# A change to a kernel

A Trainium2 kernel in raw Bass. Each change is traced through the code before it is run; then its result is given, and at the end why.

## The inputs

From the reference program:

~~~python
D_MODEL = 1024
BATCH = 1
SEQ = 256
DEPTH = 1
MIX = D_MODEL // 2
GM_CHUNK = 128
GM_GROUPS = 4
GM_GW = MIX // GM_GROUPS
CONV_WIDTH = 4
LRU_BLOCKS = 8
LRU_BW = MIX // LRU_BLOCKS
LRU_C = 8.0
N_HEADS = 8
HEAD_DIM = MIX // N_HEADS
N_KV = 2
HPG = N_HEADS // N_KV
CMP_LEN = 32
CMP_STRIDE = 16
SLC_LEN = 64
SLC_TOPN = 8
WIN = 512
Q_BLOCK = 128
NSA_Q = N_HEADS * HEAD_DIM
NSA_KV = N_KV * HEAD_DIM
POOL_WINDOWS = (2, 4, 8, 16)
POOL_GROUPS = len(POOL_WINDOWS)
POOL_GW = MIX // POOL_GROUPS
N_BRANCH = 4
N_GROUPS = 4
EXPERTS_PER_GROUP = 4
N_EXPERTS = N_GROUPS * EXPERTS_PER_GROUP
EXPERT_TOPK = 2
D_EXPERT = D_MODEL // 2
EPS = 1e-6
NEG_INF = -1e30
FORCE_SCORE = 1e6
IN_SPLITS = (MIX, MIX, MIX, MIX, NSA_Q, 6 * NSA_KV, 3 * N_HEADS, MIX, N_BRANCH * D_MODEL)
N_IN = sum(IN_SPLITS)
_gather_bg = jax.vmap(jax.vmap(_gather_blocks))
DEPTH_2 = 2
CHUNK = 64
HEAD_DIM_2 = 64
NORM_EPS = 1e-6
D_RWKV = D_MODEL // 2
N_RWKV_HEADS = D_RWKV // HEAD_DIM_2
D_CONV = D_MODEL // 2
def setup_inputs(seed=0):
    out = dict(first_inputs(seed))
    for name, value in second_inputs(seed + 1).items():
        if name != "x":
            out[name + "_2"] = value
    return out
def setup_inputs(seed=0):
    import zlib
    import numpy as np
    out = dict(_drawn_inputs(seed))
    spreads = {}
    factors = {'gm_norm_g': 8.0,
     'gm_b': 2.703,
     'lru_ba': 8.0,
     'lru_bx': 8.0,
     'cmp_pe': 8.0,
     'pool_scale': 2.914,
     'router_b_expert': 4.842,
     'a_lnx_g_2': 4.844,
     'a_lnx_b_2': 3.607,
     'b_ln_g_2': 3.477,
     'b_ln_b_2': 3.665,
     'c_q_norm_g_2': 7.591,
     'c_k_norm_g_2': 8.0,
     'router_b_group': 8.0}
    for name, (base, spread) in spreads.items():
        noise = np.random.default_rng([zlib.crc32(name.encode()), seed]).standard_normal(out[name].shape)
        drawn = base * np.exp(spread * noise) if base else spread * noise
        out[name] = jnp.asarray(drawn.astype(out[name].dtype))
    for name, factor in factors.items():
        out[name] = (out[name] * factor).astype(out[name].dtype)
    return out
~~~

## The kernel

This version passes the check below. Parts that the changes do not touch are left out, as marked.

~~~python
import numpy as np
import concourse.bass as bass
from concourse import mybir
from contextlib import ExitStack
FP32 = mybir.dt.float32
BF16 = mybir.dt.bfloat16
F32R = mybir.dt.float32r
ACT = mybir.ActivationFunctionType
ALU = mybir.AluOpType
AX = mybir.AxisListType
P = 128
D = 1024
T = 256
KD = D // P
# ... lines 15 to 17 left out
UNIT = 2048
# ... lines 19 to 21 left out
RING = 6
# ... lines 23 to 25 left out
N_HEADS, N_TYPES = 8, 3
N_CMP = 15
N_FOX = 16
# ... lines 29 to 108 left out
def pack(parts, given):
    out = np.zeros((P, sum(w for _, w in parts)), np.float32)
    table, _ = offsets(parts)
# ... lines 112 to 122 left out
def lay_out(a):
# ... lines 124 to 160 left out
    two = lambda v: np.concatenate([v, v]).reshape(P, 1)
# ... lines 162 to 173 left out
def build(nc, x_t, stream, small_1, cmp_w1, small_2, consts, out):
    n_units = stream.shape[0]
    assert n_units % RING == 0
    with ExitStack() as ctx:
# ... lines 178 to 180 left out
        def S(name):
            if name not in sems:
                sems[name] = ctx.enter_context(nc.semaphore("s_" + name))
            return sems[name]
        ring = sb("ring", [P, RING, UNIT])
# ... lines 186 to 188 left out
        X = sb("X", [P, KD, T])
        H = sb("H", [P, KD, T])
        SQ = sb("SQ", [P, KD, T])
        rstd = sb("rstd", [P, T])
# ... lines 193 to 203 left out
        bank = [ctx.enter_context(nc.psum_tensor(f"bank{n}", [P, 512], FP32)) for n in range(8)]
        def C(name, *dims):
            a, w = OFF_C[name]
            return con[:, a:a + w]
# ... lines 208 to 213 left out
        def tiles(ap, n):
            return ap.rearrange("p (m t) -> p m t", m=n)
# ... lines 216 to 223 left out
        cut = Carve(arena, ARENA)
# ... lines 225 to 228 left out
        mg = tiles(cut(4 * KD * T), 4 * KD)
        after_mg = cut.at
# ... lines 231 to 237 stand in the diff
        cw1_flat = cut(2 * 32 * HD)
# ... lines 239 to 245 stand in the diff
        late = arena[:, after_mg - 16 * T:after_mg]
# ... lines 247 to 249 left out
        v_c = cut(2 * HD)
# ... lines 251 to 260 stand in the diff
        gsum, rt_w2 = route[:, 56:64], route[:, 286:288]
        cut = Carve(arena, ARENA)
        kkt, qt, kh, bh = (tiles(cut(MT * T), MT) for _ in range(4))
        bon, gup = (tiles(cut(MT * T), MT) for _ in range(2))
# ... lines 265 to 271 left out
        cut = Carve(arena, ARENA, phase)
# ... lines 273 to 283 left out
        cut = Carve(arena, ARENA)
        fq = tiles(cut(2 * KD * T), 2 * KD)
        f_sq, f_rs = (tiles(cut(2 * 2 * T), 2) for _ in range(2))
        f_v = tiles(cut(TT * D), TT)
# ... lines 288 to 294 stand in the diff
            return tiny[:, at:at + width]
# ... lines 296 to 303 left out
        GROUPS = (["u0", "u1", "v0", "v1", "ga0", "ga1", "re0", "re1", "q0", "q1", "kvc", "ks", "vs", "kw", "vw",
                   "g24", "xd0", "xd1"] + [f"mg{n}" for n in range(16)])
        GI = {name: n for n, name in enumerate(GROUPS)}
        PARTS = ["ks", "kw", "g24"]
        FULL, unit = {}, 0
# ... lines 309 to 322 left out
        N_SLOTS = N_HEADS * N_TYPES
# ... lines 324 to 330 left out
        for name in GI:
            if FULL[name][0] in ("ab", "c"):
                FULL[name] = ("unit_used", D_UNITS[FULL[name][0]] + FULL[name][1])
        STEP0, SPLIT0 = {"moe": 0}, {"moe": 0}
        for n in range(4):
            STEP0[f"ffn{n}"] = MOE_STEPS + n * FFN_STEPS
# ... lines 337 to 345 stand in the diff
        def split_order(name, steps, eng, split, use):
            def trip(used, first, static, i=None, half=None):
                split(first, static, i)
                use(used, static % 2, half)
# ... lines 350 to 359 left out
            use(steps - 1, (steps - 1) % 2)
# ... lines 361 to 370 stand in the diff
            sp.dma_start(X[:, :, :], x_t.rearrange("(k p) t -> p k t", p=P)).then_inc(S("x"), 16)
            def load(s, unit):
                sp.dma_start(ring[:, s, :], unit.rearrange("a p n -> (a p) n")).then_inc(S(f"unit{s}"), 16)
# ... lines 374 to 380 left out
            with sp.Fori(0, n_units // RING - 1) as i:
                for s in range(RING):
                    sp.wait_ge(S("unit_used"), i * RING + s + 1)
                    load(s, stream[bass.ds(i * RING + (RING + s), 1), :, :])
            sp.wait_ge(S("out"), 1)
            sp.dma_start(out.rearrange("(k p) t -> p k t", p=P), X[:, :, :]).then_inc(S("stored"), 16)
            sp.wait_ge(S("stored"), 16)
        @block.gpsimd
        def _(pool):
            chain = [0]
            def link(ins):
                chain[0] += 1
                ins.then_inc(S("pool_chain"), 1)
                pool.wait_ge(S("pool_chain"), chain[0])
# ... lines 395 to 399 left out
            pool.wait_ge(S("proj_free"), GI["xd1"] + 1)
            link(pool.tensor_tensor(win_a[:, :, 1:16 + T], xd[:, :, 1:16 + T], xd[:, :, 0:15 + T], ALU.add))
            src, dst = win_a, win_b
            for m, w in enumerate(WINDOWS):
                if m < MT - 1:
                    link(pool.tensor_tensor(dst[:, m + 1:, w:16 + T], src[:, m + 1:, w:16 + T],
                                            src[:, m + 1:, 0:16 + T - w], ALU.add))
                first = C("pool_n").rearrange("p (m t) -> p m t", m=4)[:, m, :]
                link(pool.tensor_tensor(first_cols[:, m, :], src[:, m, 16:32], first, ALU.mult))
                link(pool.tensor_scalar(src[:, m, 16:16 + T], src[:, m, 16:16 + T], 1.0 / w, None, ALU.mult))
                link(pool.tensor_copy(src[:, m, 16:32], first_cols[:, m, :]))
# ... lines 411 to 417 stand in the diff
                b = h % 2
# ... lines 419 to 421 left out
                m = C("mask3")
# ... lines 423 to 426 left out
        def _(act):
            chain = [0]
            def link(ins):
                chain[0] += 1
# ... lines 431 to 437 stand in the diff
                src = bank[5 + n % 2][:, 0:dst.free_size()]
                if len(dst.shape) == 3:
                    src = tiles(src, dst.shape[1])
                act.activation(dst, src, func, scale=scale).then_inc(S("proj_free"), 1)
            def root_mean(name, scale=1.0 / D, eps=0, width=T):
# ... lines 443 to 468 left out
            act.wait_ge(S("proj_free"), GI["v1"] + 1)
            for t in range(TT):
                link(act.activation(tiles(v_junk, 2)[:, t, :], v1[:, t, :], ACT.Square, accum_out=v_ss[:, t:t + 1]))
            act.wait_ge(S("con"), 16)
            act.activation(v_rstd, v_ss, ACT.Sqrt, bias=C("eps")[:, 0:1], scale=1.0 / MIX).then_inc(S("v_sums"), 1)
# ... lines 474 to 487 stand in the diff
                act.wait_ge(S("pt_full"), n + 1)
                if n >= 2:
# ... lines 490 to 496 stand in the diff
                if j == 1:
                    act.wait_ge(S("side_full"), SI["hid"] + 1)
                    act.activation(hid_c[:, :, 0:N_CMP], tiles(bank[7][:, 0:32], 2)[:, :, 0:N_CMP], gelu).then_inc(S("side_free"), 1)
                if j == 2:
                    act.wait_ge(S("lam_abs"), 1)
                    act.activation(lam_z, lam_t, ACT.Exp, scale=-1.0).then_inc(S("lam_z"), 1)
                    act.wait_ge(S("lam_u"), 1)
                    act.activation(lam_l, lam_t, ACT.Ln).then_inc(S("lam_l"), 1)
                if j in (7, 8, 9, 10):
                    name, dst, bias = (("wa0", th_r, hb_a), ("wa1", th_r, hb_a), ("wx0", th_i, hb_x),
                                       ("wx1", th_i, hb_x))[j - 7]
                    act.wait_ge(S("side_full"), SI[name] + 1)
                    for t in range(2):
                        m = 2 * (j % 2 == 0) + t
                        ins = act.activation(dst[:, m, :], bank[7][:, t * T:(t + 1) * T], ACT.Tanh,
                                             bias=bias[:, m:m + 1], scale=0.5)
                    ins.then_inc(S("side_free"), 1)
                if j in (11, 12):
                    name = f"po{j - 11}"
                    act.wait_ge(S("side_full"), SI[name] + 1)
                    for t in range(2):
                        m = 2 * (j - 11) + t
                        ins = act.activation(yd[:, m, :], bank[7][:, t * T:(t + 1) * T], ACT.Copy,
                                             scale=P1("pool_s")[:, m:m + 1])
                    ins.then_inc(S("side_free"), 1)
                if j == 13:
                    act.wait_ge(S("log_a"), 1)
                    act.activation(th_i[:, :, :], th_r[:, :, :], ACT.Tanh).then_inc(S("tanh_l"), 1)
                    act.activation(th_r[:, :, :], th_r[:, :, :], ACT.Exp).then_inc(S("decay"), 1)
                if j == 15:
                    act.wait_ge(S("e_ok"), 1)
                    act.activation(e_b[:, :, :], e_b[:, :, :], ACT.Sqrt).then_inc(S("e_root"), 1)
# ... lines 529 to 536 stand in the diff
                lap = 16 * (unit // RING + 1)
                act.wait_ge(S(f"unit{unit % RING}"), lap if i is None else i * 16 + lap)
                act.wait_ge(S("unit_used"), n + (D_UNITS[name] - SPLIT + 1))
                act.activation(w_hi[:, unit % SPLIT, :], ring[:, unit % RING, :], ACT.Copy).then_inc(S("w_hi"), 1)
# ... lines 541 to 543 left out
            def h_rounded(n):
                for k in range(KD):
                    act.wait_ge(S("normed"), n * KD + k + 1)
                    act.activation(h_hi[:, k, :], H[:, k, :], ACT.Copy).then_inc(S("h_hi"), 1)
# ... lines 548 to 554 left out
            act.activation(gsum, gsum, ACT.Exp).then_inc(S("rt_e"), 1)
            act.wait_ge(S("rt_2"), 1)
            act.activation(rt_w2, rt_w2, ACT.Exp).then_inc(S("rt_e"), 1)
            def silu_steps(name, steps):
                u0 = D_UNITS[name]
                def use(s, parity, half=None):
                    act.wait_ge(S("unit_used"), u0 + 2 if isinstance(s, int) and s == 0 else s * 3 + (u0 + 1))
                    act.activation(sil[parity], tiles(bank[4 + 2 * parity][:, :], 2), ACT.Silu)\
                       .then_inc(S("silu_done"), 1)
                split_order(name, steps, act, lambda n, static, i=None: split(name, n, static, i), use)
            silu_steps("moe", MOE_STEPS)
            act.wait_ge(S("out_1"), 1)
# ... lines 567 to 583 stand in the diff
                h_rounded(3 + (first - 3) // 2)
                silu_steps(f"ffn{n}", FFN_STEPS)
# ... lines 586 to 596 left out
            act.activation(pp[0:HD, 12, :], pp[0:HD, 12, :], ACT.Tanh).then_inc(S("lora_in"), 1)
            act.activation(pp[:, 13, :], pp[:, 13, :], ACT.Tanh, scale=0.5).then_inc(S("lora_in"), 1)
# ... lines 599 to 602 left out
            for m in range(MT):
                act.activation(lw[:, m, :], bank[m // 2][:, (m % 2) * T:(m % 2 + 1) * T], ACT.Tanh,
                               bias=hd_base[:, m:m + 1], scale=0.5).then_inc(S("lora_out"), 1)
            for m in range(MT):
                act.activation(rate[:, m, :], bank[2 + m // 2][:, (m % 2) * T:(m % 2 + 1) * T], ACT.Tanh,
                               bias=hi_base[:, m:m + 1], scale=0.5).then_inc(S("lora_out"), 1)
            for n in range(2, 6):
                evac(f"ab{n}", pr[:, 2 * n:2 * n + 2, 1:1 + T], ACT.Copy)
            for n in range(2):
                act.wait_ge(S("side_full"), SI[f"gu{n}"] + 1)
                act.activation(gup[:, 2 * n:2 * n + 2, :], tiles(bank[7][:, :], 2), ACT.Copy).then_inc(S("side_free"), 1)
# ... lines 614 to 618 left out
            act.activation(e_p[:, :, :], e_p[:, :, :], ACT.Exp).then_inc(S("exps"), 1)
            act.activation(e_n[:, :, :], cum_l[:, :, :], ACT.Exp, scale=-1.0).then_inc(S("exps"), 1)
            act.wait_ge(S("kk_used"), 1)
            act.activation(e_l[:, :, :], cum_l[:, :, :], ACT.Exp).then_inc(S("exps"), 1)
# ... lines 623 to 647 left out
            act.activation(ctmp[:, :, :], cacc[:, :, :], ACT.Square).then_inc(S("ln_sq"), 1)
            root_mean("ln2", scale=1.0 / MIX, eps=2)
            act.wait_ge(S("ln_scaled"), 1)
            for m in range(MT):
                act.activation(H[:, MT + m, :], cacc[:, m, :], ACT.Silu, bias=P2("ln_b")[:, m:m + 1],
                               scale=P2("ln_g")[:, m:m + 1]).then_inc(S("y_conv"), 1)
            act.wait_ge(S("unit_used"), D_UNITS["ab_out"] + 1)
# ... lines 655 to 665 left out
            for n in range(8):
                act.wait_ge(S(FULL[f"c{n}"][0]), FULL[f"c{n}"][1])
                if n >= 2:
                    act.wait_ge(S("side_full"), SI[f"hs{n - 2}"] + 1)
                act.activation(f_sq[:, n % 2, :], bank[5 + GI[f"c{n}"] % 2][:, :], ACT.Square).then_inc(S("f_sq"), 1)
# ... lines 671 to 677 left out
            act.activation(fe[0:N_FOX, :], fa[0:N_FOX, :], ACT.Exp, scale=-1.0).then_inc(S("f_exp"), 1)
            act.wait_ge(S("f_one"), 1)
            act.activation(fl[0:N_FOX, :], fa[0:N_FOX, :], ACT.Ln).then_inc(S("f_log"), 1)
            for n in range(8):
                act.wait_ge(S("side_full"), SI[f"cb{n}"] + 1)
                act.activation(f_cum[:, 2 * n:2 * n + 2, :], tiles(bank[7][:, :], 2), ACT.Copy).then_inc(S("side_free"), 1)
            def fox_slot(n):
# ... lines 685 to 703 stand in the diff
            ffn(3, 13)
        @block.vector
        def _(dve):
            chain = [0]
            def link(ins):
                chain[0] += 1
                ins.then_inc(S("dve_chain"), 1)
                dve.wait_ge(S("dve_chain"), chain[0])
            def h_left(nth):
                for half in range(2):
                    ks = slice(4 * half, 4 * half + 4)
                    dve.wait_ge(S("h_hi"), nth * KD + 4 * half + 4)
# ... lines 716 to 725 left out
            def norm(n, side, gain, dst):
                dve.wait_ge(S("side_free"), SI[side] + 1)
                link(dve.reciprocal(rstd[:, :], rstd[:, :]))
                for k in range(KD):
                    dve.scalar_tensor_tensor(dst[:, k, :], X[:, k, :], gain[:, k:k + 1], rstd[:, :], ALU.mult,
                                             ALU.mult).then_inc(S("normed"), 1)
# ... lines 732 to 796 left out
            def soft_2(n):
                b, h, kind = n % 2, n // 3, n % 3
                dve.wait_ge(S("exp_done"), 2 * (n + 1))
                inv = inv_sum[:, 2 * b:2 * b + 2]
                link(dve.reciprocal(inv, row_sum[:, 2 * b:2 * b + 2]))
                link(dve.tensor_tensor(inv, inv, gates3[:, :, 3 * h + kind], ALU.mult))
                for t in range(TT):
                    i = inv[:, t:t + 1]
                    if kind == 0:
                        w = p_cmp[:, t * P:t * P + N_CMP]
# ... lines 807 to 813 stand in the diff
                link(dve.tensor_scalar(xc[:, m, :], rec[:, m, 0:T], w[:, m:m + 1], P1("conv_b")[:, m:m + 1],
# ... lines 815 to 848 left out
            def recur_3():
                dve.wait_ge(S("e_root"), 1)
                link(dve.scalar_tensor_tensor(xc[:, :, :], e_b[:, :, :], 0.5, xc[:, :, :], ALU.mult, ALU.mult))
                for m in range(MT):
# ... lines 853 to 859 stand in the diff
                    compressed()
                    lam_1()
                if j == 3:
                    lam_2()
                if 3 <= j <= 6:
                    conv(j - 3)
                if j == 12:
                    recur_1()
                if j == 14:
                    recur_2()
                if j == 15:
                    recur_3()
            def run_slot(n):
                if n < N_SLOTS:
# ... lines 874 to 881 stand in the diff
            for n in range(4):
                for half in range(2):
                    unit = 2 * n + half
                    dve.wait_ge(S("unit_used"), D_UNITS["branch"] + unit + 1)
                    for b in range(2):
                        d0 = 4 * half + 2 * b
                        dst = SQ if n == 0 else H
# ... lines 889 to 894 left out
            dve.tensor_scalar(H[:, :, :], SQ[:, :, :], 0.5, None, ALU.mult).then_inc(S("merged"), 1)
            def add_square(name, dst, src=None):
                for n in range(SQUARE):
                    dve.wait_ge(S("unit_used"), D_UNITS[name] + n + 1)
# ... lines 899 to 962 left out
            def hid_steps(name, steps, experts=False):
                s0 = STEP0[name]
                def use(s, parity, half=None):
                    dve.wait_ge(S("silu_done"), s + (s0 + 1))
                    up = tiles(bank[5 + 2 * parity][:, :], 2)
                    dve.tensor_tensor(hid, sil[parity], up, ALU.mult).then_inc(S("hid_32"), 1)
# ... lines 969 to 982 left out
            dve.wait_ge(S("unit_used"), D_UNITS["moe"] + 3 * MOE_STEPS)
# ... lines 984 to 987 left out
            norm(2, "norm2", P1("nf"), X)
            def add_normed(n, gain_index, half):
                gain = P2("n")[:, gain_index * KD:(gain_index + 1) * KD]
                if half:
                    link(dve.tensor_scalar(half_gain, gain, 0.5, None, ALU.mult))
# ... lines 993 to 1004 stand in the diff
                pre_norm(first, 6 * layer + place)
# ... lines 1006 to 1010 left out
            dve.wait_ge(S("normed"), 3 * KD)
# ... lines 1012 to 1015 left out
            def shift(n):
                dve.wait_ge(S("proj_free"), GI[f"ab{n}"] + 1)
                two = slice(2 * n, 2 * n + 2)
# ... lines 1019 to 1084 left out
            def conv_taps(count):
                for k in range(taps_done[0], min(taps_done[0] + count, CONV_B)):
                    for m in range(MT):
                        w = P2("conv_w")[:, MT * k + m:MT * k + m + 1]
                        src = glu[:, m, k:k + T]
# ... lines 1090 to 1177 left out
            def head_norm(n):
                dve.wait_ge(S("side_free"), SI[f"hs{n}"] + 1)
                link(dve.reciprocal(f_rs[:, n % 2, :], f_rs[:, n % 2, :]))
                gain = qg8 if n < 4 else P2("kg")
# ... lines 1182 to 1207 left out
            def fox_slot(n):
                if n < N_FOX:
# ... lines 1210 to 1214 left out
                    dve.tensor_tensor(fat_s[:, b, :], bank[b][:, 0:384], f_mc[:, b, :], ALU.add).then_inc(S("fsc_free"), 1)
# ... lines 1216 to 1220 left out
                if 1 <= n <= N_FOX:
                    b = (n - 1) % 2
                    dve.wait_ge(S("fexp_done"), 2 * n)
# ... lines 1224 to 1240 stand in the diff
            dve.tensor_copy(half_gain, half_gain).then_inc(S("out"), 1)
        @block.tensor
        def _(pe):
            def unit_ready(n, count=None):
                pe.wait_ge(S(f"unit{n % RING}"), 16 * (n // RING + 1) if count is None else count)
                return ring[:, n % RING, :].rearrange("p (k n) -> p k n", k=KD)
            def side_begin(name):
                if SI[name]:
                    pe.wait_ge(S("side_free"), SI[name])
# ... lines 1250 to 1257 stand in the diff
                n = GI[name]
                if n >= 2:
                    pe.wait_ge(S("proj_free"), n - 1)
                return bank[5 + n % 2]
            def project(ps, weights, src=H):
                for k in range(KD):
                    ins = pe.matmul(ps, weights(k), src[:, k, :], start=(k == 0), stop=(k == KD - 1))
                return ins
            def project_tokens(ps, weights, width):
                for t in range(TT):
                    for k in range(KD):
# ... lines 1269 to 1278 stand in the diff
            for name in ("u0", "u1", "v0", "v1", "ga0", "ga1", "re0", "re1", "q0", "q1", "kvc"):
                ps, w = group_begin(name), unit_ready(FULL[name][1] - 1)
                if name[0] == "v":
                    project_tokens(ps, lambda k: w[:, k, :], UC).then_inc(S("unit_used"), 1)
                else:
                    unit_channels(ps, w)
            for k_name, v_name in (("ks", "vs"), ("kw", "vw")):
# ... lines 1286 to 1292 left out
                project_tokens(ps, lambda k: w[:, k, P:2 * P], P).then_inc(S("unit_used"), 1)
            pe.wait_ge(S("sm1"), 16)
            w_gate = P1("w_gate").rearrange("p (k n) -> p k n", k=KD)
            project_tokens(group_begin("g24"), lambda k: w_gate[:, k, :], 24).then_inc(S("part_full"), 1)
# ... lines 1297 to 1332 left out
            def pairs(name, w, src, ready, count):
                ps = side_begin(name)
                pe.wait_ge(S(ready), count)
                for t in range(2):
# ... lines 1337 to 1343 stand in the diff
                    compress_hidden()
                if j == 3:
                    compress_out()
                if j in (7, 8):
                    pairs(f"wa{j - 7}", wa, xc, "xc", MT)
                if j in (9, 10):
# ... lines 1350 to 1356 stand in the diff
                ps = bank[n % 2]
# ... lines 1358 to 1369 left out
            def turn(n):
                pe.wait_ge(S("p_ok"), n + 1)
# ... lines 1372 to 1378 stand in the diff
            def values(n):
                h, kind = n // 3, n % 3
                g, pair = h // 4, h // 2
                pe.wait_ge(S("pt_free"), n + 1)
                if n % 6 == 0 and pair >= 2:
                    pe.wait_ge(S("o_free"), pair - 1)
                o = bank[4][HD * (h % 2):HD * (h % 2) + HD, (pair % 2) * T:(pair % 2) * T + T]
                w = att_t[:, n % 2, :]
                if kind == 0:
                    ins = pe.matmul(o, v_c[:, g * HD:(g + 1) * HD], w[:, 0:T], start=True, stop=False)
                else:
                    v = vn[:, kind - 1, :].rearrange("p (t d) -> p t d", t=TT)[:, :, g * HD:(g + 1) * HD]
                    pe.matmul(o, v[:, 0, :], w[:, 0:T], start=False, stop=False)
                    ins = pe.matmul(o[:, P:T], v[:, 1, :], w[:, T:T + P], start=False, stop=(kind == 2))
                ins.then_inc(S("pv_done"), 1)
# ... lines 1394 to 1403 stand in the diff
                pe.wait_ge(S(ready[n][0]), ready[n][1])
                if n == 3:
                    pe.wait_ge(S("side_free"), SI["po1"] + 1)
                src = y
                for half in range(2):
# ... lines 1409 to 1418 left out
                    ins.then_inc(S("unit_used"), 1)
            def square(name, src, ready, count):
                pe.wait_ge(S(ready), count)
                for n in range(SQUARE):
# ... lines 1423 to 1425 left out
                    ins.then_inc(S("unit_used"), 1)
# ... lines 1427 to 1429 left out
            pe.wait_ge(S("normed"), 2 * KD)
            w_route = P1("w_route").rearrange("p (k n) -> p k n", k=KD)
            project_tokens(bank[7], lambda k: w_route[:, k, :], 20).then_inc(S("side_full"), 1)
            def gated(name, steps, last_side, nth):
# ... lines 1434 to 1437 left out
                def halves(ps, w, x_hi, x_lo, terms, first, h_ready=False):
# ... lines 1439 to 1502 left out
            def pre_norm(n):
                norm_sums(n, f"n{n}")
                pe.wait_ge(S("normed"), (3 + (n - 3) // 2 + 1) * KD)
# ... lines 1506 to 1511 left out
            def ab_unit(n):
                unit_channels(group_begin(f"ab{n}"), unit_ready(FULL[f"ab{n}"][1] - 1))
# ... lines 1514 to 1520 stand in the diff
                for m in range(MT):
                    ins = pe.matmul(bank[2 * half + m // 2][:, (m % 2) * T:(m % 2 + 1) * T],
# ... lines 1523 to 1535 left out
            def head_sums(name, src, ready, count):
                ps = side_begin(name)
                pe.wait_ge(S(ready), count)
                pe.matmul(ps[:, :], C("head1"), src, start=True, stop=True).then_inc(S("side_full"), 1)
# ... lines 1540 to 1665 left out
            project(ps[0:N_FOX, 0:T], lambda k: w_f[:, k, :]).then_inc(S("side_full"), 1)
            for n in range(8, 12):
                ps, w = group_begin(f"c{n}"), unit_ready(FULL[f"c{n}"][1] - 1)
                project_tokens(ps, lambda k: w[:, k, :], UC).then_inc(S("unit_used"), 1)
            pe.wait_ge(S("f_cum"), 1)
            for n in range(8):
                ps = side_begin(f"cb{n}")
                for c in range(2):
                    h = 2 * n + c
                    pick = C("ident")[0:N_FOX, h:h + 1].to_broadcast([N_FOX, P])
                    ins = pe.matmul(ps[:, c * T:(c + 1) * T], pick, fc[0:N_FOX, :], start=True, stop=True)
# ... lines 1677 to 1683 stand in the diff
                    if n >= 2:
                        pe.wait_ge(S("fsc_free"), n - 1)
                    for t in range(TT):
# ... lines 1687 to 1703 stand in the diff
                    o = bank[4][HD * (h % 2):HD * (h % 2) + HD, (pair % 2) * T:(pair % 2) * T + T]
# ... lines 1705 to 1712 stand in the diff
INPUTS = ["x_t", "stream", "small_1", "cmp_w1", "small_2", "consts"]
# ... lines 1714 to 1727 left out
~~~

## The check

Each version is built for the chip and then run in the instruction-level simulator with its race detector on. The run must end, and the outputs must be finite and agree with the reference within bounds. A version can fail by a data race, a semaphore race, a deadlock, NaN or inf, wrong values, a read of memory that it has not written, or a refusal by the build. The simulator fills memory that was never written with NaN and refuses most reads of bytes that still belong to an earlier tile.

## Change 1, to the kernel above

~~~diff
--- before.py
+++ after.py
@@ -231,7 +231,8 @@
         q1 = tiles(cut(MT * T), MT)
         xd = tiles(cut(MT * (16 + T)), MT)
         rec = tiles(cut(MT * 260), MT)
-        kvc = tiles(cut(2 * T), 2)
+        kvc_flat = cut(2 * T)
+        kvc = tiles(kvc_flat, 2)
         kd = tiles(cut(4 * T), 4)
         vn = tiles(cut(2 * TT * P), 2)
         v1 = tiles(cut(TT * MIX), TT)
@@ -239,7 +240,8 @@
         cw1 = cw1_flat.rearrange("p (c l e) -> p c l e", c=2, l=32)
         xc, th_r, th_i, e_b = (tiles(cw1_flat[:, n * 1024:(n + 1) * 1024], MT) for n in range(4))
         att_sp = cut(4 * 384)
-        att_s, att_p = tiles(att_sp[:, 0:768], 2), tiles(att_sp[:, 768:1536], 2)
+        att_s = tiles(att_sp[:, 0:768], 2)
+        att_p = [att_sp[:, 768:1152], att_sp[:, 1152:1536], kvc_flat[:, 0:384]]
         att_t = tiles(cut(2 * 384), 2)
         p_cmp = cut(2 * P)
         kpe = att_sp[:, 0:2 * 32 * 16].rearrange("p (c l n) -> p c l n", c=2, l=32)
@@ -251,10 +253,10 @@
         gates3 = tiles(cut(TT * 24), TT)
         v_junk = SQ[:, 4:8, :].rearrange("p k t -> p (k t)")
         first_cols = tiles(cut(4 * 16), 4)
-        junk = cut(T)
         cut = Carve(gated_32, GATED_32)
         sil = [tiles(cut(2 * T), 2) for _ in range(2)]
         hid = tiles(cut(2 * T), 2)
+        scratch = (sil[0], sil[1])
         comb_all = tiles(cut(N_EXP * T), N_EXP)
         route = cut(512)
         route_pick = tiles(route[:, 112:144], 2)
@@ -288,7 +290,8 @@
         f_gate = tiles(cut(KD * T), KD)
         f_cum = tiles(cut(N_FOX * T), N_FOX)
         f_mc = tiles(cut(2 * 384), 2)
-        fat_s, fat_p, fat_t = (tiles(cut(2 * 384), 2) for _ in range(3))
+        fat_s, fat_t = (tiles(cut(2 * 384), 2) for _ in range(2))
+        fat_p = tiles(cut(3 * 384), 3)
         f_o = tiles(cut(KD * T), KD)
         fz, fa, fe, fl, fc, fm = (cut(T) for _ in range(6))
         def small(at, width):
@@ -337,9 +340,9 @@
             SPLIT0[f"ffn{n}"] = 3 * STEP0[f"ffn{n}"]
         SQ0 = {"w_out": 0, "ab_out": SQUARE, "c_out": 2 * SQUARE}
         def fox_schedule(run_slot, run_gate):
-            for n in range(N_FOX + 2):
-                if n < 4:
-                    run_gate(n)
+            for n in range(N_FOX + 3):
+                if n < 8:
+                    run_gate(n // 2, n % 2)
                 run_slot(n)
         def up_count(name, s):
             return s * 3 + (D_UNITS[name] + 1)
@@ -361,10 +364,12 @@
             split(3 * steps - 1, 3 * steps - 1)
         def schedule(run_slot, run_mg):
             for j in range(16):
-                run_mg(j)
-                if j >= 3:
-                    for n in (2 * (j - 3), 2 * (j - 3) + 1):
-                        run_slot(n)
+                for half in range(2):
+                    run_mg(j, half)
+                    if j >= 3:
+                        run_slot(2 * (j - 3) + half)
+            for n in range(26, N_SLOTS + 3):
+                run_slot(n)
         block = ctx.enter_context(nc.Block())
         @block.sync
         def _(sp):
@@ -411,7 +416,7 @@
                 pool.tensor_tensor(xd[:, m, 16:16 + T], src[:, m, 16:16 + T], xd[:, m, 16:16 + T], ALU.subtract)\
                     .then_inc(S("pooled"), 1)
                 src, dst = dst, src
-            pool.wait_ge(S("added"), 1)
+            pool.wait_ge(S("added"), 4)
             link(pool.memset(pr[:, :, 0:1], 0.0))
             pool.memset(glu[:, :, 0:CONV_B - 1], 0.0).then_inc(S("zeroed_2"), 1)
             for h in range(N_FOX):
@@ -431,7 +436,9 @@
                 ins.then_inc(S("act_chain"), 1)
                 act.wait_ge(S("act_chain"), chain[0])
             def squares(n):
-                act.activation(SQ[:, :, :], X[:, :, :], ACT.Square).then_inc(S("squares"), 1)
+                for b in range(4):
+                    act.activation(SQ[:, 2 * b:2 * b + 2, :], X[:, 2 * b:2 * b + 2, :], ACT.Square)\
+                       .then_inc(S("squares"), 1)
             def evac(name, dst, func, scale=1.0):
                 n = GI[name]
                 act.wait_ge(S(FULL[name][0]), FULL[name][1])
@@ -474,14 +481,14 @@
             def exp(n):
                 act.wait_ge(S("max_ok"), n + 1)
                 b = n % 2
-                if n >= 2:
-                    act.wait_ge(S("pt_full"), n - 1)
+                if n >= 3:
+                    act.wait_ge(S("pt_full"), n - 2)
                 for t in range(TT):
                     if n % 3 == 0:
                         dst, src = p_cmp[:, t * P:t * P + N_CMP], att_s[:, b, t * 16:t * 16 + N_CMP]
                     else:
                         a, z = (0, P) if t == 0 else (P, 3 * P)
-                        dst, src = att_p[:, b, a:z], att_s[:, b, a:z]
+                        dst, src = att_p[n % 3][:, a:z], att_s[:, b, a:z]
                     act.activation(dst, src, ACT.Exp, bias=neg_max[:, 2 * b + t:2 * b + t + 1],
                                    accum_out=row_sum[:, 2 * b + t:2 * b + t + 1]).then_inc(S("exp_done"), 1)
             def weights_out(n):
@@ -490,7 +497,9 @@
                     act.wait_ge(S("pv_done"), n - 1)
                 w = 2 * P if n % 3 == 0 else 3 * P
                 act.activation(att_t[:, n % 2, 0:w], bank[2 + n % 2][:, 0:w], ACT.Copy).then_inc(S("pt_free"), 1)
-            def run_mg(j):
+            def run_mg(j, half):
+                if not half:
+                    return
                 if j == 8:
                     act.wait_ge(S("pooled"), MT)
                 evac(f"mg{j}", mg[:, 2 * j:2 * j + 2, :], ACT.Tanh, scale=0.5)
@@ -529,8 +538,8 @@
             def run_slot(n):
                 if n < N_SLOTS:
                     exp(n)
-                if 1 <= n <= N_SLOTS:
-                    weights_out(n - 1)
+                if 2 <= n < N_SLOTS + 2:
+                    weights_out(n - 2)
             schedule(run_slot, run_mg)
             def split(name, n, static, i=None):
                 unit = D_UNITS[name] + static
@@ -567,17 +576,19 @@
             squares(2)
             root_mean("norm2")
             def pre_norm(n):
-                if n > 3:
-                    act.wait_ge(S("added"), (n - 3) // 2)
-                else:
-                    act.wait_ge(S("normed"), 3 * KD)
-                squares(n)
+                for b in range(4):
+                    if n > 3:
+                        act.wait_ge(S("added"), 4 * ((n - 3) // 2 - 1) + b + 1)
+                    else:
+                        act.wait_ge(S("normed"), 2 * KD + 2 * b + 2)
+                    act.activation(SQ[:, 2 * b:2 * b + 2, :], X[:, 2 * b:2 * b + 2, :], ACT.Square)\
+                       .then_inc(S("squares"), 1)
                 root_mean(f"n{n}")
             def post_norm(n, full):
                 for b in range(4):
                     act.wait_ge(S("unit_used"), full[b])
-                    ins = act.activation(SQ[:, 2 * b:2 * b + 2, :], tiles(bank[b][:, :], 2), ACT.Square)
-                ins.then_inc(S("squares"), 1)
+                    act.activation(SQ[:, 2 * b:2 * b + 2, :], tiles(bank[b][:, :], 2), ACT.Square)\
+                       .then_inc(S("squares"), 1)
                 root_mean(f"n{n}")
             def ffn(n, first, follows=None):
                 pre_norm(first)
@@ -685,19 +696,20 @@
                 if n < N_FOX:
                     b = n % 2
                     act.wait_ge(S("fmax_ok"), n + 1)
-                    if n >= 2:
-                        act.wait_ge(S("fpt_full"), n - 1)
+                    if n >= 3:
+                        act.wait_ge(S("fpt_full"), n - 2)
                     for t, (a, z) in enumerate(((0, P), (P, 3 * P))):
-                        act.activation(fat_p[:, b, a:z], fat_s[:, b, a:z], ACT.Exp,
+                        act.activation(fat_p[:, n % 3, a:z], fat_s[:, b, a:z], ACT.Exp,
                                        bias=neg_max[:, 2 * b + t:2 * b + t + 1],
                                        accum_out=row_sum[:, 2 * b + t:2 * b + t + 1]).then_inc(S("fexp_done"), 1)
-                if 1 <= n <= N_FOX:
-                    act.wait_ge(S("fpt_full"), n)
-                    if n >= 3:
-                        act.wait_ge(S("fpv_done"), n - 2)
-                    act.activation(fat_t[:, (n - 1) % 2, :], bank[2 + (n - 1) % 2][:, 0:384], ACT.Copy)\
+                if 2 <= n < N_FOX + 2:
+                    act.wait_ge(S("fpt_full"), n - 1)
+                    if n >= 4:
+                        act.wait_ge(S("fpv_done"), n - 3)
+                    act.activation(fat_t[:, n % 2, :], bank[2 + n % 2][:, 0:384], ACT.Copy)\
                        .then_inc(S("fpt_free"), 1)
-            fox_schedule(fox_slot, lambda j: evac(f"c{12 + j}", f_gate[:, 2 * j:2 * j + 2, :], ACT.Tanh, scale=0.5))
+            fox_schedule(fox_slot, lambda j, half: half and evac(f"c{12 + j}", f_gate[:, 2 * j:2 * j + 2, :], ACT.Tanh,
+                                                                 scale=0.5))
             act.wait_ge(S("unit_used"), D_UNITS["ffn3"])
             split_first("ffn3")
             post_norm(12, squares_out("c_out"))
@@ -807,7 +819,7 @@
                         ins = dve.scalar_tensor_tensor(w, w, i, tiles(C("cmp_01"), 2)[:, t, 0:N_CMP], ALU.mult, ALU.mult)
                     else:
                         a, z = (0, P) if t == 0 else (P, 3 * P)
-                        ins = dve.tensor_scalar(att_p[:, b, a:z], att_p[:, b, a:z], i, None, ALU.mult)
+                        ins = dve.tensor_scalar(att_p[n % 3][:, a:z], att_p[n % 3][:, a:z], i, None, ALU.mult)
                 ins.then_inc(S("p_ok"), 1)
             def conv(m):
                 w = P1("conv_w")
@@ -853,7 +865,9 @@
                     ins = dve.tensor_tensor_scan(e_b[:, m, :], th_r[:, m, :], xc[:, m, :], 0.0, ALU.mult, ALU.add)
                 link(ins)
                 dve.tensor_tensor(gate[:, :, :], gate[:, :, :], e_b[:, :, :], ALU.mult).then_inc(S("y_b"), 1)
-            def run_mg(j):
+            def run_mg(j, half):
+                if not half:
+                    return
                 if j < 2:
                     gmlp(j)
                 if j == 2:
@@ -874,8 +888,8 @@
                     soft_1(n)
                 if 1 <= n <= N_SLOTS:
                     soft_2(n - 1)
-                if n >= 2 and (n - 2) % 6 == 5:
-                    p = (n - 2) // 6
+                if n >= 3 and (n - 3) % 6 == 5:
+                    p = (n - 3) // 6
                     dve.wait_ge(S("pv_done"), 6 * (p + 1))
                     dve.tensor_copy(yc[:, p, :], bank[4][:, (p % 2) * T:(p % 2) * T + T]).then_inc(S("o_free"), 1)
             schedule(run_slot, run_mg)
@@ -993,12 +1007,16 @@
                     gain = half_gain
                 dve.wait_ge(S("side_free"), SI[f"n{n}"] + 1)
                 link(dve.reciprocal(rstd[:, :], rstd[:, :]))
-                for k in range(KD):
-                    ins = dve.scalar_tensor_tensor(SQ[:, k, :], bank[k // 2][:, (k % 2) * T:(k % 2 + 1) * T],
-                                                   gain[:, k:k + 1], rstd[:, :], ALU.mult, ALU.mult)
-                link(ins)
-                dve.tensor_tensor(X[:, :, :], X[:, :, :], SQ[:, :, :], ALU.add).then_inc(S("added"), 1)
-                dve.wait_ge(S("added"), (n - 2) // 2)
+                for b in range(4):
+                    two = scratch[b % 2]
+                    for c in range(2):
+                        k = 2 * b + c
+                        ins = dve.scalar_tensor_tensor(two[:, c, :], bank[b][:, c * T:(c + 1) * T], gain[:, k:k + 1],
+                                                       rstd[:, :], ALU.mult, ALU.mult)
+                    link(ins)
+                    dve.tensor_tensor(X[:, 2 * b:2 * b + 2, :], X[:, 2 * b:2 * b + 2, :], two, ALU.add)\
+                       .then_inc(S("added"), 1)
+                dve.wait_ge(S("added"), 4 * ((n - 2) // 2))
             def pre_norm(n, gain_index):
                 norm(n, f"n{n}", P2("n")[:, gain_index * KD:(gain_index + 1) * KD], H)
             def ffn(n, first, layer, place, follows=None):
@@ -1224,17 +1242,18 @@
                     inv = inv_sum[:, 2 * b:2 * b + 2]
                     link(dve.reciprocal(inv, row_sum[:, 2 * b:2 * b + 2]))
                     link(dve.tensor_scalar(inv, inv, 0.5, None, ALU.mult))
+                    p3 = fat_p[:, (n - 1) % 3, :]
                     for t, (a, z) in enumerate(((0, P), (P, 3 * P))):
-                        ins = dve.tensor_scalar(fat_p[:, b, a:z], fat_p[:, b, a:z], inv[:, t:t + 1], None, ALU.mult)
+                        ins = dve.tensor_scalar(p3[:, a:z], p3[:, a:z], inv[:, t:t + 1], None, ALU.mult)
                     ins.then_inc(S("fp_ok"), 1)
-                if n >= 3 and n % 2 == 1:
-                    p = (n - 3) // 2
+                if n >= 4 and n % 2 == 0:
+                    p = (n - 4) // 2
                     dve.wait_ge(S("fpv_done"), 2 * (p + 1))
                     if p == 0:
                         dve.wait_ge(S("proj_free"), GI["c15"] + 1)
                     dve.scalar_tensor_tensor(f_o[:, p, :], f_gate[:, p, :], 1.0, bank[4][:, (p % 2) * T:(p % 2 + 1) * T],
                                              ALU.add, ALU.mult).then_inc(S("fo_free"), 1)
-            fox_schedule(fox_slot, lambda j: None)
+            fox_schedule(fox_slot, lambda j, half: None)
             split_first("ffn3")
             add_normed(12, 9, False)
             ffn(3, 13, 1, 4)
@@ -1250,8 +1269,9 @@
                 return bank[7]
             def norm_sums(n, name):
                 side_begin(name)
-                pe.wait_ge(S("squares"), n + 1)
                 for k in range(KD):
+                    if k % 2 == 0:
+                        pe.wait_ge(S("squares"), 4 * n + k // 2 + 1)
                     ins = pe.matmul(bank[7][:, 0:T], C("ones"), SQ[:, k, :], start=(k == 0), stop=(k == KD - 1))
                 ins.then_inc(S("side_full"), 1)
             def group_begin(name):
@@ -1269,10 +1289,17 @@
                         ins = pe.matmul(ps[:, t * width:(t + 1) * width], H[:, k, t * P:(t + 1) * P], weights(k),
                                         start=(k == 0), stop=(k == KD - 1))
                 return ins
-            def unit_channels(ps, w):
-                for c in range(2):
+            def unit_channels(ps, w, halves=(0, 1)):
+                for c in halves:
                     ins = project(ps[:, c * T:(c + 1) * T], lambda k: w[:, k, c * P:(c + 1) * P])
-                ins.then_inc(S("unit_used"), 1)
+                if c == 1:
+                    ins.then_inc(S("unit_used"), 1)
+            def half_unit(name, half):
+                n = FULL[name][1] - 1
+                if half == 0:
+                    unit_channels(group_begin(name), unit_ready(n), (0,))
+                else:
+                    unit_channels(bank[5 + GI[name] % 2], ring[:, n % RING, :].rearrange("p (k n) -> p k n", k=KD), (1,))
             pe.wait_ge(S("con"), 16)
             norm_sums(0, "norm0")
             pe.wait_ge(S("normed"), KD)
@@ -1337,7 +1364,10 @@
                     m = 2 * int(name[-1]) + t
                     ins = pe.matmul(ps[:, t * T:(t + 1) * T], w[:, m, :], src[:, m, :], start=True, stop=True)
                 ins.then_inc(S("side_full"), 1)
-            def run_mg(j):
+            def run_mg(j, half):
+                if half:
+                    half_unit(f"mg{j}", 1)
+                    return
                 if j in (1, 2):
                     gmlp(j - 1)
                 if j == 2:
@@ -1350,7 +1380,7 @@
                     pairs(f"wx{j - 9}", wx, xc, "xc", MT)
                 if j in (11, 12):
                     pairs(f"po{j - 11}", pool_w, xd[:, :, 16:16 + T], "pooled", MT)
-                unit_channels(group_begin(f"mg{j}"), unit_ready(FULL[f"mg{j}"][1] - 1))
+                half_unit(f"mg{j}", 0)
             def scores(n):
                 h, kind = n // 3, n % 3
                 hp, g = slice(HD * (h % 2), HD * (h % 2) + HD), h // 4
@@ -1372,7 +1402,7 @@
                 if n >= 2:
                     pe.wait_ge(S("pt_free"), n - 1)
                 ps = bank[2 + n % 2]
-                src = p_cmp if n % 3 == 0 else att_p[:, n % 2, :]
+                src = p_cmp if n % 3 == 0 else att_p[n % 3]
                 for b in range(2 if n % 3 == 0 else 3):
                     ins = pe.transpose(ps[:, b * P:(b + 1) * P], src[:, b * P:(b + 1) * P], C("ident"))
                 ins.then_inc(S("pt_full"), 1)
@@ -1394,10 +1424,10 @@
             def run_slot(n):
                 if n < N_SLOTS:
                     scores(n)
-                if 1 <= n <= N_SLOTS:
-                    turn(n - 1)
-                if n >= 2:
-                    values(n - 2)
+                if 2 <= n < N_SLOTS + 2:
+                    turn(n - 2)
+                if n >= 3:
+                    values(n - 3)
             schedule(run_slot, run_mg)
             ready = {0: ("zeroed", 1), 1: ("y_b", 1), 2: ("o_free", MT), 3: ("side_free", SI["po1"] + 1)}
             for n, y in ((0, u), (1, gate), (2, yc), (3, yd)):
@@ -1514,7 +1544,7 @@
             for n in (6, 0, 1):
                 ab_unit(n)
             pe.wait_ge(S("sm2"), 16)
-            pe.wait_ge(S("added"), 1)
+            pe.wait_ge(S("added"), 4)
             pe.wait_ge(S("lora_in"), 1)
             for half in range(2):
                 h = slice(HD * half, HD * half + HD)
@@ -1677,7 +1707,7 @@
                 ins.then_inc(S("side_full"), 1)
             pe.wait_ge(S("hn_done"), 8)
             pe.wait_ge(S("proj_free"), GI["c11"] + 1)
-            pe.wait_ge(S("added"), 4)
+            pe.wait_ge(S("added"), 16)
             def fox_slot(n):
                 if n < N_FOX:
                     h = slice(HD * (n % 2), HD * (n % 2) + HD)
@@ -1687,17 +1717,18 @@
                         ins = pe.matmul(bank[n % 2][:, P * t:P * t + P + P * t], fq[h, n // 2, t * P:(t + 1) * P],
                                         fq[h, KD + n // 2, 0:P * (t + 1)], start=True, stop=True)
                     ins.then_inc(S("fsc_full"), 1)
-                if 1 <= n <= N_FOX:
-                    b = (n - 1) % 2
-                    pe.wait_ge(S("fp_ok"), n)
-                    if n >= 3:
-                        pe.wait_ge(S("fpt_free"), n - 2)
+                if 2 <= n < N_FOX + 2:
+                    b = n % 2
+                    pe.wait_ge(S("fp_ok"), n - 1)
+                    if n >= 4:
+                        pe.wait_ge(S("fpt_free"), n - 3)
                     for a in range(3):
-                        ins = pe.transpose(bank[2 + b][:, a * P:(a + 1) * P], fat_p[:, b, a * P:(a + 1) * P], C("ident"))
+                        ins = pe.transpose(bank[2 + b][:, a * P:(a + 1) * P], fat_p[:, (n - 2) % 3, a * P:(a + 1) * P],
+                                           C("ident"))
                     ins.then_inc(S("fpt_full"), 1)
-                if n >= 2:
-                    h, b = n - 2, n % 2
-                    pe.wait_ge(S("fpt_free"), n - 1)
+                if n >= 3:
+                    h, b = n - 3, (n - 3) % 2
+                    pe.wait_ge(S("fpt_free"), n - 2)
                     pair = h // 2
                     if h % 2 == 0 and pair >= 2:
                         pe.wait_ge(S("fo_free"), pair - 1)
@@ -1705,8 +1736,7 @@
                     pe.matmul(o, f_v[:, 0, h * HD:(h + 1) * HD], fat_t[:, b, 0:T], start=True, stop=False)
                     pe.matmul(o[:, P:T], f_v[:, 1, h * HD:(h + 1) * HD], fat_t[:, b, T:T + P], start=False, stop=True)\
                         .then_inc(S("fpv_done"), 1)
-            fox_schedule(fox_slot,
-                         lambda j: unit_channels(group_begin(f"c{12 + j}"), unit_ready(FULL[f"c{12 + j}"][1] - 1)))
+            fox_schedule(fox_slot, lambda j, half: half_unit(f"c{12 + j}", half))
             square("c_out", f_o, "fo_free", KD)
             norm_sums(12, "n12")
             ffn(3, 13)
~~~

### Trace

1. Hunks in diff order.
- `kvc_flat` is named. `att_p` becomes three 384-column buffers, the third being `kvc_flat[:, 0:384]`.
- `junk` is dropped, and `scratch` names `sil[0]`, `sil[1]`.
- `fat_p` grows from two to three buffers (384 more fp32 columns).
- `fox_schedule` runs 19 trips. Each gate unit is split over two trips, `n < 8` instead of `n < 4`.
- `schedule` alternates half a projection and one slot, with a tail for slot 26.
- `squares` and `added` count by quarter (4 per norm), in ACT, DVE, PE and pool.
- `weights_out`, `turn`, `values` and their fox twins move one trip later. Banks 2, 3 and 4, `pt_full`, `pt_free`, `pv_done`, `fpt_full`, `fpt_free` and `fpv_done` are touched.
- `add_normed` adds in four pieces through `scratch`.
- PE gets `half_unit` on banks 5 and 6.

2. Third `att_p` buffer. It is first written by `exp(2)`, which waits `max_ok` 3. `scores(0)` already stands after `compress_hidden` (j=2) and `compress_out` (j=3) on PE. Are the compression reads of `kvc` over? Their builder lines are left out, but the hidden-layer matmuls consume that data before any score exists. Columns 0:128 and 128:384 are both written before the three transposes, so no byte is unwritten.

3. Reuse of `att_p` and `p_cmp`. `exp(n)` waits `pt_full` n-2, which means turn(n-3) is done. The previous user of `att_p[n % 3]` is n-3, and so is the previous user of the single `p_cmp` for n%3==0. At n=3 the wait is 1, turn(0). Exact.

4. `row_sum[2b]` stays two deep. Does `exp(n)` overwrite it before `soft_2(n-2)` reads it? DVE trip n-1 runs `soft_2(n-2)`, whose reciprocal is linked. Trip n then runs `soft_1(n)`, which must signal `max_ok` n+1. That wait orders the read first. `neg_max` is covered by `exp_done` 2(n-1) in `soft_2(n-2)`.

5. Attention slot pipeline.
- PE trip n runs scores(n), turn(n-2), values(n-3). ACT runs exp(n), weights_out(n-2).
- turn(n-2) needs `p_ok` n-1, given in DVE trip n-1. values(n-3) needs `pt_free` n-2, given in ACT trip n-1.
- `att_t` reuse: weights_out(m) waits `pv_done` m-1, values(m-2).
- The output copy at n=8 waits `pv_done` 6, with values(5) in PE trip 8. The last, n=26, waits 24, with values(23) in PE trip 26. The ranges end together.

6. Half projections. `half_unit(name, 0)` takes `group_begin` and `unit_ready`; half 1 writes the other 256 columns of the same bank, and only then comes `unit_used`. The second half's `start=True` clears bits in the bank, but the first half's accumulation is complete, so its data stay. Is ACT ever too late? PE at (j,0) waits the evacuation of mg(j-2), which ACT does at (j-2,1), several slots back. For j=3, DVE now runs slot 0 before `lam_2`. That slot has only `soft_1(0)`, which needs `scores(0)` and no exponent, so DVE's `lam_l` wait can be met afterwards. At j=15, DVE's `e_root` wait follows slot 24, and ACT reaches the `Sqrt` after its own slot 24, which needs `p_ok` 23 from DVE trip 23. No cycle.

7. Norm counts. `norm_sums` waits 4n+1 to 4n+4, and `squares` increments four times per norm. `pre_norm(3)` waits `normed` 18, 20, 22, 24, matching pairs of X tiles. `add_normed(4)` ends at `added` 4, and PE's wait of 16 before fox is four additions. `scratch[0]` is rewritten at b=2 on the same DVE queue, after the linked write of b=1, which was issued behind the b=0 add. A use of `junk` in left-out lines cannot be judged.

8. Fox schedule, gates. Before the change all four gates ran at n=0..3 ahead of their slots. Now `run_gate(n // 2, n % 2)` runs c12 at n=0,1, c13 at 2,3, c14 at 4,5, c15 at 6,7. ACT evacuates only when `half` is 1: c12 at n=1, c13 at 3, c14 at 5, c15 at 7. Does some consumer need c15 earlier?

9. DVE in trip 4 meets `if n >= 4 and n % 2 == 0`, p=0. It waits `fpv_done` 2 and then `dve.wait_ge(S("proj_free"), GI["c15"] + 1)`. Head 1's value product is PE trip 4, so the first wait can pass. The second needs ACT's evacuation of c15 in trip 7. DVE holds there, with every trip-5 instruction behind it.

10. Can PE reach the second half of c15, in its trip 7?
- By the end of DVE trip 4 the block `1 <= n <= N_FOX` has run for n=1..4, so `fp_ok` is 4.
- PE trip 5 does turn(3), `pe.wait_ge(S("fp_ok"), n - 1)` = 4: passes.
- PE trip 6 issues c15's first half and scores(6), then waits `fp_ok` 5. That increment belongs to DVE trip 5, behind the held wait.
- PE therefore never issues `half_unit("c15", 1)`, its `unit_used` never comes, and `evac("c15", ...)` cannot run.

11. Can ACT supply `proj_free` some other way? ACT trip 5 evacuates c14, then its slot waits `fmax_ok` 6. The incrementing line is left out, but PE alone closes the ring. Only `evac` is printed incrementing `proj_free`, and the wait names the last of the gates. The semaphore ends one short at c14's count. The old order did not have this ring: c15 was produced before slot 3, and the consumer stood in trip 3.

12. Rest of the fox hunk. `fat_p[:, n % 3, :]` is protected by `fpt_full` n-2, the transpose of n-3. `fat_t` by `fpv_done` n-3 at n≥4, and `values` uses (n-3)%2, matching ACT's write of that head in trip n-1. The indices agree.

13. Weighing. The attention part, the quarter norms and the buffers close on printed waits. The ring DVE trip 4 → ACT c15 evacuation → PE trip 7 → `fp_ok` 5 → DVE trip 5 depends on no timing, so it should hold on every schedule. The forecast is that the run gets to the fox attention and stops there in a deadlock.

Verdict before the run: it deadlocks (chance of passing: 3 in 100).

### Result

The version failed with a data race.

~~~text
PsumBankConflict: PSUM bank conflict (core 0): PE WRITE(bank4) and the earlier DVE READ(bank4) both use PSUM bank 4, partitions 0-31, and nothing orders them: the earlier instruction is DVE instruction #128 and engine PE is only synchronized with DVE instructions through #127.
Prior Instruction I-1767 : DVE TensorCopy wait:S[s_pv_done]>=6 out=[dt.float32@arena_set+2048:[[26520, 128], [1, 256]]] in=[dt.float32@bank4_set:[[512, 128], [1, 256]]]  update:S[s_o_free]++1
Current Instruction I-4547 :  PE Matmult wait:S[s_pt_free]>=7 out=[dt.float32@bank4_set+256:[[512, 64], [1, 256]]] in=[dt.float32@arena_set+24144:[[26520, 128], [1, 256]], dt.float32@arena_set+25232:[[26520, 128], [1, 64]]] start_tensor_calc=True stop_tensor_calc=False tile_size=(128, 64) tile_position=(0, 0)  update:S[s_pv_done]++1
~~~

## Trying a fix

No trace step found this. The prior instruction is the pair 0 copy, reading bank 4 columns 0:256 after `pv_done` 6. The current one is `values(6)`, writing columns 256:512 after `pt_free` 7; `o_free` was waited for only from pair 2. Formerly turn(7)'s `p_ok` 8 came from DVE trip 8, behind the trip 7 copy. The line `if n >= 3 and (n - 3) % 6 == 5` moved the copy to trip 8, behind that increment: hence #127 against #128. PE must wait for the preceding pair's copy before each new pair; that bounds the bank directly. The fox twin slips identically: `fp_ok` 2p+4 now precedes the copy of pair p. Steps 9 and 10 also hold: `c15` is demanded too early, so each copy should await its own gate unit.

~~~diff
--- before.py
+++ after.py
@@ -1250,6 +1250,6 @@
                     p = (n - 4) // 2
                     dve.wait_ge(S("fpv_done"), 2 * (p + 1))
-                    if p == 0:
-                        dve.wait_ge(S("proj_free"), GI["c15"] + 1)
+                    if p % 2 == 0:
+                        dve.wait_ge(S("proj_free"), GI[f"c{12 + p // 2}"] + 1)
                     dve.scalar_tensor_tensor(f_o[:, p, :], f_gate[:, p, :], 1.0, bank[4][:, (p % 2) * T:(p % 2 + 1) * T],
                                              ALU.add, ALU.mult).then_inc(S("fo_free"), 1)
@@ -1411,6 +1411,6 @@
                 g, pair = h // 4, h // 2
                 pe.wait_ge(S("pt_free"), n + 1)
-                if n % 6 == 0 and pair >= 2:
-                    pe.wait_ge(S("o_free"), pair - 1)
+                if n % 6 == 0 and pair >= 1:
+                    pe.wait_ge(S("o_free"), pair)
                 o = bank[4][HD * (h % 2):HD * (h % 2) + HD, (pair % 2) * T:(pair % 2) * T + T]
                 w = att_t[:, n % 2, :]
@@ -1731,6 +1731,6 @@
                     pe.wait_ge(S("fpt_free"), n - 2)
                     pair = h // 2
-                    if h % 2 == 0 and pair >= 2:
-                        pe.wait_ge(S("fo_free"), pair - 1)
+                    if h % 2 == 0 and pair >= 1:
+                        pe.wait_ge(S("fo_free"), pair)
                     o = bank[4][HD * (h % 2):HD * (h % 2) + HD, (pair % 2) * T:(pair % 2) * T + T]
                     pe.matmul(o, f_v[:, 0, h * HD:(h + 1) * HD], fat_t[:, b, 0:T], start=True, stop=False)
~~~

PE trip 6p+9 waits for the copy of DVE trip 6p+8, which needs only PE trip 6p+8; the fox twin has trips 2p+5 and 2p+4. Neither closes a cycle. Gate rows 2j and 2j+1 come from unit 12+j, evacuated in ACT trip 2j+1, before DVE trip 4j+4, so the fox ring opens. The risk is a left-out use of a quarter count or of bank 4, or a `GI` order other than the likely one; the printed waits favour a pass. Chance of passing: 82 in 100.

The patched version passed the check.

The pass confirms the three hunks together; the patched version was not run on a chip. It cures the fault and keeps the later pipeline; what it rules out is the overlap of a copy with the next pair's first product, which was the fault itself. The fox hunk and the gate hunk were not tested alone, so neither is proven. The forecast's "which needs only PE trip 6p+8" is false: `soft_2` in that DVE trip also waits `exp_done` from ACT trip 6p+7. The `GI` order rested on left-out lines.

## Why change 1 failed

The deciding rule is that bank and quadrant count, not columns; the message applies it and the Trainium skill's PSUM page states it. That page measures a TensorE write against a VectorE read, disjoint columns included, as `PSUM_COLLISION` with wrong data read, so a chip would be harmed where the two overlap.

The trace in hindsight. Step 5 went wrong. "The output copy at n=8 waits `pv_done` 6, with values(5) in PE trip 8" is true but tests only that the product is ready. No step asked what keeps the next pair's first write off the bank while the copy reads, and step 13 then declared that the attention part closes. The printed `pair >= 2`, read beside the copy's new trip, shows the gap. Step 12 missed the same gap in the fox loop.

The ring of steps 9 and 10 recounts correctly, but it lies later in the program than this race, so no run shows it. The patched version lacks it: c12 is asked at p=0, c13 at p=2, c14 at p=4 and c15 at p=6. Step 13's forecast that the run gets to the fox attention was wrong, since the race is reported in the earlier attention part.

To carry over. When a pipeline stage and the PSUM read behind it move by a trip, recheck the next access to that bank by another engine in a quadrant that the read touches, other columns included, and find which increment after the read still orders it.
